# A change to a kernel

A Trainium2 kernel in raw Bass. Each change is traced through the code before it is run; then its result is given, and at the end why.

## The inputs

From the reference program:

~~~python
D_MODEL = 1024
BATCH = 1
SEQ = 256
DEPTH = 2
N_Q_HEADS = 8
N_KV_HEADS = 2
HEAD_DIM = 64
Q_GROUP = N_Q_HEADS // N_KV_HEADS
WINDOW = 128
BLOCK = 128
ROPE_THETA = 500000.0
ROT_DIM = HEAD_DIM // 4
ATTN_WIDTH = N_Q_HEADS * HEAD_DIM
KV_WIDTH = N_KV_HEADS * HEAD_DIM
NEG_INF = -1e30
CONV_WIDTH = D_MODEL // 2
CONV_K = 3
SSM_WIDTH = D_MODEL // 2
SSM_GROUP = 16
SSM_GROUPS = SSM_WIDTH // SSM_GROUP
SSM_STATE = 64
DT_MIN = 1e-3
DT_MAX = 1e-1
N_BRANCH = 3
GATE_WIDTH = N_BRANCH * D_MODEL
FFN_HIDDEN = -(-8 * D_MODEL // (3 * 256)) * 256
NORM_EPS = 1e-6
IN_SIZES = (ATTN_WIDTH, KV_WIDTH, KV_WIDTH, CONV_WIDTH, CONV_WIDTH, CONV_WIDTH, SSM_WIDTH, GATE_WIDTH)
IN_COLS = sum(IN_SIZES)
IN_SPLITS = tuple(int(v) for v in np.cumsum(IN_SIZES)[:-1])
EPS = 1e-6
CHUNK = 128
RET_HEADS = 4
RET_DK = 256
RET_DV = 512
RET_QK = RET_HEADS * RET_DK
RET_V = RET_HEADS * RET_DV
ROPE_BASE = 10000.0
SSD_INNER = 2 * D_MODEL
SSD_HEADDIM = 64
SSD_GROUPS = 4
SSD_STATE = 128
def setup_inputs(seed=0):
    out = dict(first_inputs(seed))
    for name, value in second_inputs(seed + 1).items():
        if name != "x":
            out[name + "_2"] = value
    return out
def setup_inputs(seed=0):
    import zlib
    import numpy as np
    out = dict(_drawn_inputs(seed))
    spreads = {}
    factors = {'b_gate': 5.222,
     'attn_sinks': 2.931,
     'ssm_a_re': 8.0,
     'ssm_b_re': 3.067,
     'ssm_b_im': 3.123,
     'ssm_c_re': 3.103,
     'ssm_c_im': 3.126,
     'conv_b_2': 2.879,
     'd_skip_2': 5.741,
     'ssd_norm_w_2': 3.835,
     'norm_ffn_w_2': 2.796,
     'final_norm_w_2': 2.89}
    for name, (base, spread) in spreads.items():
        noise = np.random.default_rng([zlib.crc32(name.encode()), seed]).standard_normal(out[name].shape)
        drawn = base * np.exp(spread * noise) if base else spread * noise
        out[name] = __import__('jax').numpy.asarray(drawn.astype(out[name].dtype))
    for name, factor in factors.items():
        out[name] = (out[name] * factor).astype(out[name].dtype)
    return out
~~~

## The kernel

This version passes the check below. Parts that the changes do not touch are left out, as marked.

~~~python
from contextlib import ExitStack
import concourse.bass as bass
from concourse import mybir
ALU = mybir.AluOpType
ACT = mybir.ActivationFunctionType
AX_X = mybir.AxisListType.X
F32 = mybir.dt.float32
F32R = mybir.dt.float32r
BF16 = mybir.dt.bfloat16
P = 128
T = 256
D = 1024
# ... lines 13 to 22 left out
HEADS, KV_HEADS, HD = 8, 2, 64
ROT = 16
# ... lines 25 to 43 left out
SH, SP_, SG = 32, 64, 4
NI = 16
XB = 24
TRI = 3 * P
# ... lines 48 to 54 left out
P1_N = _at
# ... lines 56 to 62 left out
P2_N = _at
C1 = {}
# ... lines 65 to 67 left out
    C1[_name] = (_at, _at + _n)
    _at += _n
C1_N = _at
# ... lines 71 to 75 left out
C2_N = _at
# ... lines 77 to 174 left out
def tasks2():
    after = {0: ("mean",), 1: ("roots",), 2: ("tok",), 3: ("h", 0), 4: ("h", 1), 5: ("h", 2), 6: ("h", 3), 7: ("lows",),
             8: ("plain",), 9: ("moved",), 10: ("dt",), 11: ("dt_copy",), 12: ("dt_rows",), 13: ("softplus",)}
    out = []
    for i in range(X20):
        out.append(("slab", i))
        if i in after:
            out.append(after[i])
        if i == 4:
            out.append(("values", 0))
        if i == 13:
            out.append(("dt_act",))
# ... lines 187 to 190 left out
    for n in range(XB):
        out.append(("slab", X20 + n))
        if n in ret:
            out.append(ret[n])
        if n == 19:
            out.append(("ret_rs", 0, 3))
    for b in range(NI):
        out.append(("slab", GR20 + b))
        if b == 0:
            out.append(ret[XB])
        if b == 2:
            out.append(("ret_rs", 3, 4))
        if b == 3:
            out.append(("dt_sums",))
        if b % 2:
            out.append(("xdt", b // 2))
    after = {}
    for b in range(NI):
        i = RO_S + 3 * (b // 2) + b % 2
        after.setdefault(i, []).extend([("sums", b)] if b % 2 == 0 else [])
        after.setdefault(i + 1, []).extend([("sums", b + 1)] if b % 2 == 0 else [])
        after.setdefault(i, []).append(("pair", b))
        after.setdefault(i + 1 + b % 2, []).extend([("pair_y", b), ("z_mul", b)])
        after.setdefault(i + 2 + b % 2, []).append(("z_sq", b))
        if b % 4 == 3:
            after.setdefault(i + 3, []).append(("z_a", b // 4))
            after.setdefault(i + (6 if b < NI - 1 else 5), []).append(("z_m", b // 4))
            after.setdefault(i + (7 if b < NI - 1 else 6), []).append(("z_rs", b // 4))
    for g in range(SG):
        after.setdefault(Z20 + 3 + 3 * g, []).append(("cb", g))
    for j, i in enumerate(Z_SLOTS):
        after.setdefault(i, []).append(("z_norm", j))
    for j, i in reversed(list(enumerate(Z_SLOTS))):
        after.setdefault(i + 1, []).insert(0, ("z_cast", j))
    after.setdefault(Z_SLOTS[-1] + 1, []).append(("z_low", NI - 1))
    for i in range(Z20, FI_S2):
        out += [("slab", i)] + after.get(i, [])
    return out
P_N = max(P1_N, P2_N)
C1_FIRST = C1["rope_c"][0]
def hybrid_kernel(nc, weights, x_t, p_d, c1_d, c2_d, decay_d, out_t):
    with ExitStack() as ctx:
        top = [16512]
        def place(name, shape, dtype=F32, at=None, lead=0):
            n = 4
            for v in shape[1:]:
                n *= v
            n += 4 * lead
            if at is None:
                at = top[0]
                top[0] += -(-n // 32) * 32
            assert at + n <= nc.sbuf_usable_end, (name, at + n)
            if lead:
                flat = nc.alloc_sbuf_tensor_at(name, [shape[0], n // 4], dtype, offset=at)
                return flat[:, lead:].rearrange("p (a b) -> p a b", a=shape[1])
            return nc.alloc_sbuf_tensor_at(name, shape, dtype, offset=at)
# ... lines 247 to 265 left out
        sel = place("sel", [P, SH], F32R)
        c1_at = top[0]
# ... lines 268 to 272 left out
        def in_arena(name, at, shape, dtype=F32, lead=0):
            return place(name, shape, dtype, arena + at, lead)
# ... lines 275 to 313 left out
        u4 = place("u4", [P, N1, 4, CH + 1], at=work_at)
# ... lines 315 to 319 left out
        soft = place("soft", [P, 10, 2, HEADS], at=work_at + 4160)
        qt = in_arena("qt", 0, [P, 2 * RH, T])
        kt = in_arena("kt", 8192, [P, 2 * RH, T])
        vr = in_arena("vr", 16384, [P, 2, NI * P])
        r_hi = in_arena("r_hi", 0, [P, NI, T], F32R)
        r_lo = in_arena("r_lo", 16384, [P, NI, T], F32R)
        sgs = in_arena("sgs", 16384, [P, KD, T])
        m_hi = in_arena("m_hi", 0, [P, KD, T], F32R)
        m_lo = in_arena("m_lo", 8192, [P, KD, T], F32R)
        rp = in_arena("rp", 32768, [P, 2, TRI])
        rdec = in_arena("rdec", 35840, [P, RH, TRI])
        lseg = in_arena("lseg", 41984, [P, 2, TRI])
        xs = in_arena("xs", 45056, [P, NI, T])
        xdt = in_arena("xdt", 61440, [P, 2, NI * P])
        sq2 = in_arena("sq2", 61440, [P, 4, T])
        sqz = in_arena("sqz", 35840, [P, 4, T])
        s_hi = in_arena("s_hi", 61440, [P, NI, T], F32R)
        yr = in_arena("yr", 77824, [P, NI, T])
        s_lo = in_arena("s_lo", 77824, [P, NI, T], F32R)
        zq = in_arena("zq", 32768, [P, T])
        mt = in_arena("mt", 94208, [P, 2, TRI])
# ... lines 341 to 347 stand in the diff
        sg = in_arena("sg", 107520, [P, 2, T])
        pr = in_arena("pr", 109568, [P, 2, T])
        dts = place("dts", [P, 12, 2, SH], at=norm_at)
        bc = place("bc", [P, 2, SG, T], at=work_at)
# ... lines 352 to 361 stand in the diff
        def par2(name, a=0, b=None):
            lo, hi = P2[name]
            return p2[:, lo + a:hi if b is None else lo + b]
        def con1(name):
            return c1[:, C1[name][0]:C1[name][1]]
        def con2(name):
            return c2[:, C2[name][0]:C2[name][1]]
        acc = [ctx.enter_context(nc.psum_tensor(f"acc{i}", [P, 512], F32)) for i in range(4)]
        mid = [ctx.enter_context(nc.psum_tensor(f"mid{i}", [P, 512], F32)) for i in range(4)]
        def sem(name):
            return ctx.enter_context(nc.semaphore(name))
# ... lines 373 to 394 left out
        v_m2 = sem("v_m2")
        logb_ok = sem("logb_ok")
        rootb_ok = sem("rootb_ok")
        v_normb = sem("v_normb")
        pe_tok = sem("pe_tok")
        a_tok = sem("a_tok")
# ... lines 401 to 407 stand in the diff
        sq_ok = sem("sq_ok")
        mean_ok = sem("mean_ok")
        log_ok = sem("log_ok")
        root_ok = sem("root_ok")
        hf_ok = sem("hf_ok")
        hhi_ok = sem("hhi_ok")
# ... lines 414 to 475 left out
        v_qk = sem("v_qk")
        a_dt = sem("a_dt")
        v_dt = sem("v_dt")
        pe_dt = sem("pe_dt")
        pe_xt = sem("pe_xt")
        v_xdt = sem("v_xdt")
        pe_cb = sem("pe_cb")
        v_cb = sem("v_cb")
        pe_bc = sem("pe_bc")
        a_l = sem("a_l")
        v_m = sem("v_m")
        pe_y2 = sem("pe_y2")
        v_ys = sem("v_ys")
        v_flo = sem("v_flo")
        v_gr = sem("v_gr")
        a_rhi = sem("a_rhi")
        v_pr = sem("v_pr")
        a_shi = sem("a_shi")
# ... lines 494 to 564 left out
        def _(pe):
            mm = nc.tensor.matmul
            def mean(at, which):
                pe.wait_ge(sum_ok, at.norm + which + 1)
                mm(mid[0][:, 0:T], con1("ones_d"), work[:, 2, :], start=True, stop=True).then_inc(mean_ok, 1)
            def last_mean(part):
# ... lines 571 to 573 left out
                else:
                    pe.wait_ge(sq_ok, Final.norm * KD + KD)
                    mm(mid[0][:, 0:T], con1("ones_d"), work[:, KD - 1, :], start=False, stop=True).then_inc(mean_ok, 1)
# ... lines 577 to 580 left out
            def gained_mean():
                pe.wait_ge(sumb_ok, 1)
                mm(mid[1][:, 0:T], con1("ones_d"), sqm[:, 2, :], start=True, stop=True).then_inc(meanb_ok, 1)
# ... lines 584 to 635 left out
            def slab_k8(at, i, t, need=None, hi=h_hi, lo=h_lo):
                weights_of(at, i)
                bank(at, t)
                products(at, i, acc[t % 4][:, 0:T], 0, P, range(KD), hi, lo, need=need).then_inc(used, 1)
# ... lines 640 to 652 left out
            def slab_k4(at, i, t, hi, lo, need=None):
                weights_of(at, i)
                bank(at, t)
                part_k4(at, i, t, range(4), hi, lo, need).then_inc(used, 1)
# ... lines 657 to 671 left out
            def slabs_long(at, i, t, n, blocks, hi, lo, need=None):
                bank(at, t)
                for m in range(n):
# ... lines 675 to 678 left out
                    products(at, i + m, acc[t % 4][:, 0:T], 0, P, ks, hi, lo, m == 0, m == n - 1, need).then_inc(used, 1)
# ... lines 680 to 787 left out
                    last = nc.tensor.transpose(mid[1][:, r * P:(r + 1) * P], vt[:, r * P:(r + 1) * P], con1("ident"))
                last.then_inc(pe_v, 1)
            def scores(at, h):
# ... lines 791 to 798 left out
                mm(dst[:, P:TRI], qk[rows, a, P:T], qk[rows, 4, :], start=True, stop=True).then_inc(pe_s, 1)
# ... lines 800 to 807 left out
                    last = nc.tensor.transpose(mid[1 + h % 2][:, j * P:(j + 1) * P], prob[:, h, j * P:(j + 1) * P], con1("ident"))
# ... lines 809 to 906 left out
            def ret_mean(at, h):
# ... lines 908 to 910 left out
                mm(mid[3][:, 0:T], con1("ones_i"), sq2[:, 0, :], start=True, stop=True).then_inc(pe_rm, 1)
            def dt(at):
                pe.wait_ge(v_dt, at.n * 4 + 1)
# ... lines 914 to 920 left out
            def dt_rows(at):
                pe.wait_ge(a_dt, at.n * 5 + 2)
# ... lines 923 to 926 left out
            def dt_sums(at):
                pe.wait_ge(consts2, 16)
                pe.wait_ge(v_dt, at.n * 4 + 3)
                pe.wait_ge(a_yr, at.n * 16 + 16)
                tri = con2("tri")
                la = dts[:, 8, :, :]
                a0 = 2 * SH
                mm(mid[0][:, a0:a0 + SH], tri[:, 0:P], la[:, 0, :], start=True, stop=True)
                mm(mid[0][:, a0 + SH:a0 + 2 * SH], tri[:, P:T], la[:, 0, :], start=True, stop=False)
                mm(mid[0][:, a0 + SH:a0 + 2 * SH], tri[:, T:TRI], la[:, 1, :], start=False, stop=True)
                for k in range(2):
                    rows = slice(SH * k, SH * k + SH)
                    mm(mid[0][rows, P:P + T], la[:, 0, :], tri[:, 0:T], start=True, stop=False, tile_position=(0, SH * k))
                    last = mm(mid[0][rows, T:P + T], la[:, 1, :], tri[:, T:TRI], start=False, stop=True,
                              tile_position=(0, SH * k))
                last.then_inc(pe_dt, 1)
            def turn_xs(at, m):
# ... lines 944 to 948 left out
                for b in range(2):
                    for r in range(2):
                        c = (2 * b + r) * P
                        last = nc.tensor.transpose(mid[1 + m % 2][:, c:c + P], xs[:, 2 * m + b, r * P:(r + 1) * P],
                                                   con1("ident"))
                last.then_inc(pe_xt, 1)
# ... lines 955 to 961 stand in the diff
                    pe.wait_ge(v_cb, at.n * 4 + g)
# ... lines 963 to 980 stand in the diff
                if b >= 2:
                    pe.wait_ge(v_ys, at.n * 16 + (b - 1))
                if b >= 7 and b % 4 == 3:
                    pe.wait_ge(v_zm, at.n * 4 + b // 4)
                dst = mid[2 + b % 2]
                for n in range(2):
                    h = 2 * b + n
                    rows = slice(SP_ * n, SP_ * n + SP_)
                    mm(dst[rows, 0:T], xdt[:, 0, h * SP_:(h + 1) * SP_], mt[:, n, 0:T], start=True, stop=False,
                       tile_position=(0, SP_ * n))
                    last = mm(dst[rows, P:T], xdt[:, 1, h * SP_:(h + 1) * SP_], mt[:, n, T:TRI],
                              start=False, stop=True, tile_position=(0, SP_ * n))
                last.then_inc(pe_y2, 1)
            def ssd_mean(at, g):
                pe.wait_ge(v_zsum, at.n * 4 + (g + 1))
                pe.wait_ge(v_ys, at.n * 16 + min(4 * g + 6, NI))
                mm(mid[3][:, 0:T], con1("ones_i"), zq[:, :], start=True, stop=True).then_inc(pe_zm, 1)
# ... lines 998 to 1067 left out
        def _(act):
            def split(at, i):
# ... lines 1070 to 1072 left out
                nc.scalar.copy(w_hi[:, slot, :], w_raw[:, slot, :]).then_inc(hi_done, 1)
# ... lines 1074 to 1079 left out
            def gained(at, second, b):
                gain = (par2 if second else par1)("g_ffn", b, b + 1)
                wait_x(act, at, second, 1, b)
                nc.scalar.activation(g_hi[:, b, :], x[:, b, :], ACT.Identity, scale=gain).then_inc(gain_hi, 1)
            def ln_exp():
                nc.scalar.preload_act_table_set("natural_log_exp_and_others")
            def roots_of(at, which):
                act.wait_ge(mean_ok, at.norm + (which + 1))
                nc.scalar.activation(root[:, :], mid[0][:, 0:T], ACT.Ln, bias=EPS).then_inc(log_ok, 1)
                act.wait_ge(log_ok, at.norm + (which + 1))
                nc.scalar.activation(rinv[:, :], root[:, :], ACT.Exp, scale=-0.5).then_inc(root_ok, 1)
            def middle_roots(at):
# ... lines 1092 to 1094 left out
                nc.scalar.activation(rinv[:, :], root[:, :], ACT.Exp, scale=-0.5).then_inc(root_ok, 1)
            def plain_roots():
                act.wait_ge(meanb_ok, 1)
                nc.scalar.activation(root[:, :], mid[0][:, 0:T], ACT.Ln, bias=EPS).then_inc(logb_ok, 1)
                act.wait_ge(logb_ok, 1)
                nc.scalar.activation(r1[:, :], root[:, :], ACT.Exp, scale=-0.5).then_inc(rootb_ok, 1)
            def cast_h(at, j):
                act.wait_ge(hf_ok, at.split * 4 + (j + 1))
                nc.scalar.copy(h_hi[:, 2 * j:2 * j + 2, :], work[:, 2 * j:2 * j + 2, :]).then_inc(hhi_ok, 1)
            def raw(gain, b):
                nc.scalar.activation(g_hi[:, b, :], x[:, b, :], ACT.Identity, scale=gain[:, b:b + 1]).then_inc(start_hi, 1)
            def residual(at, second, b):
# ... lines 1107 to 1111 left out
                if at.split + 1 == 2 * DEPTH:
                    nc.scalar.activation(xg[:, b, :], x[:, b, :], ACT.Identity, scale=con1("g_final")[:, b:b + 1]).then_inc(xg_ok, 1)
                if at.split + 1 == DEPTH:
                    nc.scalar.activation(sqm[:, b, :], x[:, b, :], ACT.Square, scale=con1("g_mid")[:, b:b + 1]).then_inc(sqm_ok, 1)
# ... lines 1116 to 1157 left out
            def prep(at):
                nc.scalar.activation(tiny[:, 0, :], par1("log_dt"), ACT.Exp).then_inc(a_prep, 1)
            def prep_c(at):
                act.wait_ge(v_prep, at.n * 3 + 1)
                nc.scalar.activation(tiny[:, 2, :], tiny[:, 1, :], ACT.Exp).then_inc(a_prep, 1)
                act.wait_ge(v_prep, at.n * 3 + 2)
                nc.scalar.activation(tiny[:, 26, :], tiny[:, 5, :], ACT.Sin).then_inc(a_prep, 1)
                nc.scalar.activation(tiny[:, 27, :], tiny[:, 6, :], ACT.Sin, bias=HALF_PI).then_inc(a_prep, 1)
# ... lines 1166 to 1178 left out
            def turned_copy(at, g):
                part, first = g // 4, 4 * (g % 4)
                act.wait_ge(pe_tr, at.n * 8 + (g + 1))
                nc.scalar.copy(bt[:, part, first:first + 4, :].rearrange("p a s -> p (a s)"), mid[g % 4][:, :]).then_inc(a_bt, 1)
# ... lines 1183 to 1197 left out
            def gelu(at):
                nc.scalar.preload_act_table(ACT.Gelu_apprx_tanh)
                for blk in range(N1):
# ... lines 1201 to 1204 left out
                    nc.scalar.copy(ys_hi[:, blk, :], ysg[:, blk, :]).then_inc(a_yshi, 1)
                nc.scalar.preload_act_table(ACT.Sigmoid)
            def probs(at, h):
# ... lines 1208 to 1210 left out
                nc.scalar.copy(probt[:, h % 2, :], mid[1 + h % 2][:, 0:TRI]).then_inc(a_pt, 1)
            def attended(at, a):
                act.wait_ge(pe_pv, at.n * 8 + (2 * a + 2))
                nc.scalar.copy(o_hi[:, a, :], mid[0][:, 0:T]).then_inc(a_ohi, 1)
            def first_slab(at, i):
# ... lines 1216 to 1226 left out
                elif i < G0:
# ... lines 1228 to 1232 left out
                    if part == 2:
                        wait_out(act, at, i)
                        nc.scalar.copy(cv_hi[:, b, :], cy[:, b % 2, :]).then_inc(a_chi, 1)
                elif i < CO0:
                    evac(at, i, i, gate[:, i - G0, :], bank[:, 0:T], ACT.Sigmoid, bias=par1("b_gate", i - G0, i - G0 + 1))
                elif GL0 <= i < AO0:
# ... lines 1239 to 1241 left out
                    nc.scalar.copy(yv_hi[:, a:a + 2, :], yv[:, a:a + 2, :]).then_inc(a_yvhi, 1)
# ... lines 1243 to 1245 left out
                elif SO0 <= i < MX0:
                    act.wait_ge(v_mg, at.n * 4 + (i - SO0 + 1))
                    a = 2 * (i - SO0)
                    nc.scalar.copy(h_hi[:, a:a + 2, :], work[:, a:a + 2, :]).then_inc(a_mhi, 1)
# ... lines 1250 to 1257 left out
            for b in range(KD // 2):
                nc.scalar.activation(xd[:, b, :], x[:, b, :], ACT.Identity, scale=gain1[:, b:b + 1]).then_inc(a_xd, 1)
# ... lines 1260 to 1262 left out
            def cast_x(j):
# ... lines 1264 to 1267 left out
                nc.scalar.copy(g_hi[:, 2 * j:2 * j + 2, :], xd[:, 2 * j:2 * j + 2, :]).then_inc(start_hi, 2)
# ... lines 1269 to 1281 left out
            for n in range(DEPTH):
                at = Layer(False, n)
                for task in tasks1(n):
# ... lines 1285 to 1298 left out
                    elif task[0] == "vt_copy":
                        act.wait_ge(pe_v, n + 1)
                        nc.scalar.copy(vrow[:, :, :], mid[1][:, 0:T]).then_inc(a_v, 1)
# ... lines 1302 to 1310 left out
            def values(at, c):
# ... lines 1312 to 1314 left out
                for r in range(2):
                    b = 2 * (c % 2) + r
                    nc.scalar.activation(vr[:, r, c * VCOLS:(c + 1) * VCOLS], acc[b][:, :], ACT.Identity,
                                         scale=rtok[:, r:r + 1]).then_inc(out[b], 2)
            def conv_silu(at, b):
                wait_out(act, at, X20 + b)
                dst = xs[:, b, :] if b < NI else bc[:, (b - NI) // SG, b % SG, :]
                nc.scalar.activation(dst, cv[:, b % 2, :], ACT.Silu).then_inc(a_xs, 1)
            def ret_out(at, h):
                act.wait_ge(pe_ry, at.n * 4 + (h + 1))
                for e in range(2):
                    nc.scalar.copy(yr[:, 4 * h + 2 * e:4 * h + 2 * e + 2, :], mid[e][:, :]).then_inc(a_yr, 1)
                    nc.scalar.activation(sq2[:, 2 * e:2 * e + 2, :], mid[e][:, :], ACT.Square).then_inc(a_yr, 1)
            def z_roots(at, g):
# ... lines 1329 to 1331 left out
                nc.scalar.activation(rr[:, g, :], rr[:, g, :], ACT.Exp, scale=-0.5).then_inc(a_zroot, 1)
            def roots(at, lo, hi):
                which = 0 if lo == 0 else 1
                ln_exp()
                act.wait_ge(v_rm, at.n * 4 + hi)
                nc.scalar.activation(rr[:, lo:hi, :], ms[:, lo:hi, :], ACT.Ln).then_inc(a_log2, 1)
                act.wait_ge(a_log2, at.n * 2 + (which + 1))
                nc.scalar.activation(rr[:, lo:hi, :], rr[:, lo:hi, :], ACT.Exp, scale=-0.5).then_inc(a_root2, 1)
            def dt_copy(at):
                act.wait_ge(pe_dt, at.n * 3 + 1)
                nc.scalar.copy(dth[0:SH, :], mid[1][0:SH, 0:T]).then_inc(a_dt, 1)
            def dt(at):
                act.wait_ge(v_dt, at.n * 4 + 2)
                nc.scalar.activation(dts[:, 2, :, :], dts[:, 1, :, :], ACT.Exp, scale=-1.0).then_inc(a_dt, 1)
                nc.scalar.activation(dts[:, 7, 0, :], par2("a_log"), ACT.Exp).then_inc(a_dt, 1)
# ... lines 1347 to 1354 stand in the diff
                    act.wait_ge(v_m, at.n * 16 + b)
                else:
# ... lines 1357 to 1364 stand in the diff
                if b >= 4:
                    act.wait_ge(v_zsum, at.n * 4 + b // 4)
                nc.scalar.activation(sqz[:, b % 4, :], xs[:, b, :], ACT.Square).then_inc(a_zsq, 1)
            def cast_r(at, b):
                act.wait_ge(v_gr, at.n * 16 + (b + 1))
                nc.scalar.copy(r_hi[:, b, :], pr[:, b % 2, :]).then_inc(a_rhi, 1)
            def cast_s(at, j):
                act.wait_ge(v_pr, at.n * 16 + (j + 1))
                nc.scalar.copy(s_hi[:, Z_ORDER[j], :], pr[:, j % 2, :]).then_inc(a_shi, 1)
            def second_slab(at, i):
# ... lines 1375 to 1378 left out
                elif X20 <= i < GR20:
# ... lines 1380 to 1384 left out
                    nc.scalar.activation(cv[:, b % 2, :], acc[i % 4][:, 0:T], ACT.Identity, scale=evac_conv,
                                         bias=par2("conv_b", b, b + 1)).then_inc(a_cv, 1)
# ... lines 1387 to 1412 left out
            for n in range(DEPTH):
                at = Layer(True, n)
                act.dma_start(rdec[:, :, :], decay_d).then_inc(decays, 16)
                for task in tasks2():
                    if task[0] == "slab":
                        second_slab(at, task[1])
                    elif task[0] == "roots":
# ... lines 1420 to 1423 left out
                        nc.scalar.copy(wdt_hi[:, :, :], par2("w_dt").rearrange("p (k h) -> p k h", k=KD)).then_inc(a_dt, 1)
# ... lines 1425 to 1429 left out
                    elif task[0] == "tok":
                        act.wait_ge(pe_tok, n + 1)
                        nc.scalar.copy(rtok[:, :], mid[2][:, 0:2]).then_inc(a_tok, 1)
# ... lines 1433 to 1457 left out
        def _(dve):
            tt, ts, stt = nc.vector.tensor_tensor, nc.vector.tensor_scalar, nc.vector.scalar_tensor_tensor
            copy = nc.vector.tensor_copy
            ADD, SUB, MUL, MAX, MIN = ALU.add, ALU.subtract, ALU.mult, ALU.max, ALU.min
# ... lines 1462 to 1468 left out
            def split(at, i):
                slot = i % RING
                dve.wait_ge(hi_done, at.slab + (i + 1))
                tt(w_lo[:, slot, :], w_raw[:, slot, :], w_hi[:, slot, :].bitcast(F32), SUB).then_inc(lo_v, 1)
            def gained(at, second, b):
# ... lines 1474 to 1476 left out
                stt(g_lo[:, b, :], x[:, b, :], gain, g_hi[:, b, :].bitcast(F32), MUL, SUB).then_inc(gain_lo, 1)
            def root_of(at, which):
                step = (at.norm + which) * 3
                dve.wait_ge(root_ok, at.norm + (which + 1))
                stt(rtmp[:, :], mid[0][:, 0:T], EPS, rinv[:, :], ADD, MUL).then_inc(v_norm, 1)
                dve.wait_ge(v_norm, step + 1)
                stt(rtmp[:, :], rtmp[:, :], -0.5, rinv[:, :], MUL, MUL).then_inc(v_norm, 1)
                dve.wait_ge(v_norm, step + 2)
                stt(rinv[:, :], rtmp[:, :], 1.5, rinv[:, :], ADD, MUL).then_inc(v_norm, 1)
            def wait_root(at, which):
                dve.wait_ge(v_norm, (at.norm + which) * 3 + 3)
            def scaled_x(at, gain, dst, j):
                stt(dst[:, 2 * j, :], x[:, 2 * j, :], gain[:, 2 * j:2 * j + 1], rinv[:, :], MUL, MUL)
                stt(dst[:, 2 * j + 1, :], x[:, 2 * j + 1, :], gain[:, 2 * j + 1:2 * j + 2], rinv[:, :], MUL, MUL).then_inc(hf_ok, 1)
            def scaled_first(j):
                a = slice(2 * j, 2 * j + 2)
                tt(work[:, a, :], xd[:, a, :], rinv[:, :].unsqueeze(1).to_broadcast([P, 2, T]), MUL).then_inc(hf_ok, 1)
            def low_h(at, j):
                dve.wait_ge(hhi_ok, at.split * 4 + (j + 1))
                a = slice(2 * j, 2 * j + 2)
                tt(h_lo[:, a, :], work[:, a, :], h_hi[:, a, :].bitcast(F32), SUB).then_inc(h_ok, 1)
            def raw(split_n, gain, b):
                dve.wait_ge(start_hi, split_n * KD + (b + 1))
                stt(g_lo[:, b, :], x[:, b, :], gain[:, b:b + 1], g_hi[:, b, :].bitcast(F32), MUL, SUB).then_inc(start_lo, 1)
# ... lines 1501 to 1525 left out
            def middle_mean():
                dve.wait_ge(meanb_ok, 1)
                ts(m2[:, :], mid[0][:, 0:T], EPS, EPS, ADD, MUL).then_inc(v_m2, 1)
                dve.wait_ge(v_m2, 1)
                tt(m2[:, :], m2[:, :], mid[1][:, 0:T], ADD).then_inc(v_m2, 1)
            def middle_root(at):
# ... lines 1532 to 1535 left out
                stt(rtmp[:, :], rtmp[:, :], -0.5, rinv[:, :], MUL, MUL).then_inc(v_norm, 1)
                dve.wait_ge(v_norm, step + 2)
                stt(rinv[:, :], rtmp[:, :], 1.5, rinv[:, :], ADD, MUL).then_inc(v_norm, 1)
            def plain_root():
                dve.wait_ge(rootb_ok, 1)
                stt(rtmp[:, :], mid[0][:, 0:T], EPS, r1[:, :], ADD, MUL).then_inc(v_normb, 1)
                dve.wait_ge(v_normb, 1)
                stt(rtmp[:, :], rtmp[:, :], -0.5, r1[:, :], MUL, MUL).then_inc(v_normb, 1)
                dve.wait_ge(v_normb, 2)
                stt(r1[:, :], rtmp[:, :], 1.5, r1[:, :], ADD, MUL).then_inc(v_normb, 1)
# ... lines 1546 to 1556 left out
            def ffn(at, second, own=None):
# ... lines 1558 to 1563 left out
                def pair(now, first):
                    for b in range(2):
# ... lines 1566 to 1581 left out
                        copy(f_hi[:, k, :], f_prod[:, b:b + 1, :]).then_inc(ff_hi, 1)
# ... lines 1583 to 1721 left out
            def power(at, own, p):
# ... lines 1723 to 1725 left out
                lo, hi = P1["b_re"][0], P1["b_im"][1]
# ... lines 1727 to 1759 left out
            def rot(at, own, j):
# ... lines 1761 to 1774 left out
                tt(flat[1], flat[1], tm[:, 0, :], SUB).then_inc(dve_step, 1)
# ... lines 1776 to 1810 left out
            def maxima(at, own):
# ... lines 1812 to 1815 left out
                tt(soft[:, 4, :, :], sinks, soft[:, 1, :, :], SUB).then_inc(v_max, 1)
# ... lines 1817 to 1826 left out
            def attended(at, a):
                dve.wait_ge(a_ohi, at.n * 4 + (a + 1))
                tt(o_lo[:, a, :], mid[0][:, 0:T], o_hi[:, a, :].bitcast(F32), SUB).then_inc(v_olo, 1)
            def gelu(at):
                for blk in range(N1):
                    dve.wait_ge(a_yshi, at.n * N1 + (blk + 1))
                    tt(ys_lo[:, blk, :], ysg[:, blk, :], ys_hi[:, blk, :].bitcast(F32), SUB).then_inc(v_yslo, 1)
            def conv_lo(at, b):
                dve.wait_ge(a_chi, at.n * 4 + (b + 1))
                tt(cv_lo[:, b, :], cy[:, b % 2, :], cv_hi[:, b, :].bitcast(F32), SUB).then_inc(v_clo, 1)
            def first_slab(at, own, i):
# ... lines 1838 to 1844 left out
                elif C0 <= i < G0:
                    b, part = (i - C0) // 3, (i - C0) % 3
                    if part == 1:
# ... lines 1848 to 1855 left out
                        ts(y, zpad[:, 8:8 + T], w[2], None, MUL).then_inc(dve_step, 1)
                        dve.wait_ge(dve_step, own.next())
                        stt(y, zpad[:, 7:7 + T], w[1], y, MUL, ADD).then_inc(dve_step, 1)
                        dve.wait_ge(dve_step, own.next())
                        stt(y, zpad[:, 6:6 + T], w[0], y, MUL, ADD).then_inc(dve_step, 1)
# ... lines 1861 to 1874 left out
                elif AO0 <= i < MX0:
# ... lines 1876 to 1886 left out
                    else:
                        tt(work[:, mine, :], work[:, mine, :], add, ADD).then_inc(v_mg, 1)
                        dve.wait_ge(a_mhi, at.n * 4 + (n + 1))
                        tt(h_lo[:, mine, :], work[:, mine, :], h_hi[:, mine, :].bitcast(F32), SUB).then_inc(v_mlo, 1)
                elif GL0 <= i < AO0:
# ... lines 1892 to 1896 left out
                    tt(yv_lo[:, mine, :], yv[:, mine, :], yv_hi[:, mine, :].bitcast(F32), SUB).then_inc(v_yvlo, 1)
# ... lines 1898 to 1909 left out
            for b in range(KD // 2, KD):
                ts(xd[:, b, :], x[:, b, :], gain1[:, b:b + 1], None, MUL).then_inc(v_xd, 1)
            prep_c(start, own)
            split(start, DIRECT)
            for j in range(4):
# ... lines 1915 to 1919 left out
                tt(g_lo[:, 2 * j:2 * j + 2, :], xd[:, 2 * j:2 * j + 2, :], g_hi[:, 2 * j:2 * j + 2, :].bitcast(F32),
                   SUB).then_inc(start_lo, 2)
# ... lines 1922 to 1927 left out
            for n in range(DEPTH):
                at = Layer(False, n)
                for task in tasks1(n):
# ... lines 1931 to 1973 left out
                        maxima(at, own)
                    elif task[0] == "normalize":
                        normalize(at, own)
                    elif task[0] == "gelu_lo":
                        gelu(at)
                    elif task[0] == "pv_lo":
# ... lines 1980 to 1989 stand in the diff
                wait_used(dve, at, i)
                first, second = acc[(i - 1) % 4][:, 0:T], acc[i % 4][:, 0:T]
                t0, t1 = rp[:, 0, 0:T], rp[:, 1, 0:T]
                tt(dst[:, 2 * h, :], first, con2("cos"), MUL)
                tt(t0, second, con2("sin"), MUL)
                tt(dst[:, 2 * h + 1, :], first, con2("sin"), MUL).then_inc(out[(i - 1) % 4], 1)
                tt(t1, second, con2("cos"), MUL).then_inc(out[i % 4], 1)
                wait_out(dve, at, i)
                tt(dst[:, 2 * h, :], dst[:, 2 * h, :], t0, SUB)
                tt(dst[:, 2 * h + 1, :], dst[:, 2 * h + 1, :], t1, ADD).then_inc(v_qk, 1)
                dve.wait_ge(v_qk, at.n * 8 + ((i - Q20) // 2 + 1))
            def conv(at, own, i):
# ... lines 2002 to 2004 left out
                for j in (1, 2, 3):
                    w = par2("conv_w", (3 - j) * XB + b, (3 - j) * XB + b + 1)
                    op = stt(y[:, j:T], bank[:, 0:T - j], w, y[:, j:T], MUL, ADD)
# ... lines 2008 to 2011 left out
            def dt(at, own):
                dve.wait_ge(pe_dt, at.n * 3 + 2)
                tt(dts[:, 0, :, :], mid[0][:, 0:2 * SH].rearrange("p (r h) -> p r h", r=2),
                   par2("dt_b").unsqueeze(1).to_broadcast([P, 2, SH]), ADD).then_inc(dve_step2, 1)
                dve.wait_ge(dve_step2, own.next())
                stt(dts[:, 1, :, :], dts[:, 0, :, :], -1.0, dts[:, 0, :, :], MUL, MAX).then_inc(v_dt, 1)
                dve.wait_ge(a_dt, at.n * 5 + 4)
                e, s, s2, q = (dts[:, k, :, :] for k in (2, 3, 4, 5))
                ts(s, e, 2.0, None, ADD).then_inc(dve_step2, 1)
# ... lines 2021 to 2027 left out
                ts(q, s2, 1.0 / 17, None, MUL).then_inc(dve_step2, 1)
                for k in range(15, 1, -2):
                    dve.wait_ge(dve_step2, own.next())
                    stt(q, q, 1.0 / k, s2, ADD, MUL).then_inc(dve_step2, 1)
                dve.wait_ge(dve_step2, own.next())
                stt(q, q, 1.0, s, ADD, MUL).then_inc(dve_step2, 1)
                dve.wait_ge(dve_step2, own.next())
                tt(q, q, q, ADD).then_inc(dve_step2, 1)
                dve.wait_ge(dve_step2, own.next())
                stt(dts[:, 6, :, :], dts[:, 0, :, :], 0.0, q, MAX, ADD).then_inc(dve_step2, 1)
                dve.wait_ge(dve_step2, own.next())
                stt(dts[:, 8, :, :], dts[:, 6, :, :], -1.0, dts[:, 7, 0, :].unsqueeze(1).to_broadcast([P, 2, SH]),
                    MUL, MUL).then_inc(v_dt, 1)
            def dt_sums(at):
                dve.wait_ge(pe_dt, at.n * 3 + 3)
                dve.wait_ge(a_dt, at.n * 5 + 5)
# ... lines 2044 to 2051 stand in the diff
                    dve.wait_ge(decays, at.n * 16 + 16)
                elif h >= 2:
                    dve.wait_ge(pe_ry, at.n * 4 + (h - 1))
                tt(rp[:, h % 2, :], mid[2][:, 0:TRI], rdec[:, h, :], MUL).then_inc(v_rp, 1)
            def newton(own, m, root_):
                tt(m, m, root_, MUL).then_inc(dve_step2, 1)
                dve.wait_ge(dve_step2, own.next())
                stt(m, m, -0.5, root_, MUL, MUL).then_inc(dve_step2, 1)
                dve.wait_ge(dve_step2, own.next())
                stt(root_, m, 1.5, root_, ADD, MUL).then_inc(dve_step2, 1)
# ... lines 2062 to 2069 left out
            def z_sum(at, own, g):
                dve.wait_ge(a_zsq, at.n * 16 + (4 * g + 4))
                squares_sum(own, sqz, zq[:, :], v_zsum)
            def roots(at, own, lo, hi):
                dve.wait_ge(a_root2, at.n * 2 + (1 if lo == 0 else 2))
                newton(own, ms[:, lo:hi, :], rr[:, lo:hi, :])
            def turned_xs(at, m):
                dve.wait_ge(pe_xt, at.n * 8 + (m + 1))
                for b in range(2):
                    blk = 2 * m + b
                    last = tt(xdt[:, :, blk * P:(blk + 1) * P].rearrange("p r (h c) -> p r h c", h=2),
                              mid[1 + m % 2][:, b * T:(b + 1) * T].rearrange("p (r h c) -> p r h c", r=2, h=2),
                              dts[:, 6, :, 2 * blk:2 * blk + 2].unsqueeze(3).to_broadcast([P, 2, 2, SP_]), MUL)
# ... lines 2083 to 2096 stand in the diff
                    MUL, ADD).then_inc(v_ys, 1)
            def z_mul(at, b):
                wait_out(dve, at, Z20 + b)
                dve.wait_ge(v_ys, at.n * 16 + (b + 1))
                tt(xs[:, b, :], xs[:, b, :], yr[:, b, :], MUL).then_inc(v_z, 1)
            def z_norm(at, j):
# ... lines 2103 to 2105 left out
                stt(pr[:, j % 2, :], xs[:, blk, :], par2("norm", blk, blk + 1), rr[:, blk // 4, :], MUL, MUL).then_inc(v_pr, 1)
                if j:
                    z_low(at, j - 1)
            def z_low(at, j):
                blk = Z_ORDER[j]
                dve.wait_ge(a_shi, at.n * 16 + (j + 1))
                tt(s_lo[:, blk, :], pr[:, j % 2, :], s_hi[:, blk, :].bitcast(F32), SUB).then_inc(v_slo, 1)
# ... lines 2113 to 2115 left out
            def low_r(at, b):
                dve.wait_ge(a_rhi, at.n * 16 + (b + 1))
                tt(r_lo[:, b, :], pr[:, b % 2, :], r_hi[:, b, :].bitcast(F32), SUB).then_inc(v_flo, 1)
            def second_slab(at, own, i):
# ... lines 2120 to 2146 left out
                elif SO_S + KD <= i < WO_S:
                    n, part = (i - SO_S - KD) // 2, (i - SO_S) % 2
                    if part == 1:
# ... lines 2150 to 2158 left out
                        copy(m_hi[:, n, :], work[:, n, :]).then_inc(dve_step2, 1)
                        dve.wait_ge(dve_step2, own.next())
                        tt(m_lo[:, n, :], work[:, n, :], m_hi[:, n, :].bitcast(F32), SUB).then_inc(v_mlo2, 1)
# ... lines 2162 to 2170 left out
            for n in range(DEPTH):
                at = Layer(True, n)
                for task in tasks2():
# ... lines 2174 to 2189 left out
                    elif task[0] == "lows":
                        for j in range(4):
                            low_h(at, j)
                        dve.wait_ge(a_dt, at.n * 5 + 1)
                        tt(wdt_lo[:, :, :], par2("w_dt").rearrange("p (k h) -> p k h", k=KD), wdt_hi[:, :, :].bitcast(F32),
                           SUB).then_inc(v_dt, 1)
# ... lines 2196 to 2205 left out
                    elif task[0] == "ret_m":
                        dve.wait_ge(pe_rm, at.n * 4 + (task[1] + 1))
                        ts(ms[:, task[1], :], mid[3][:, 0:T], EPS, None, ADD).then_inc(v_rm, 1)
# ... lines 2209 to 2222 left out
                    elif task[0] == "z_m":
                        dve.wait_ge(pe_zm, at.n * 4 + (task[1] + 1))
                        ts(ms[:, task[1], :], mid[3][:, 0:T], EPS, None, ADD).then_inc(v_zm, 1)
# ... lines 2226 to 2237 left out
            for j in range(4):
                pair = slice(2 * j, 2 * j + 2)
                tt(work[:, pair, :], xg[:, pair, :], rinv[:, :].unsqueeze(1).to_broadcast([P, 2, T]), MUL).then_inc(hf_ok, 1)
def kernel(x, norm_mix, w_in, b_gate, attn_sinks, w_attn_o, conv_w, w_conv_o, ssm_a_re, ssm_a_im, ssm_b_re, ssm_b_im,
# ... lines 2242 to 2274 left out
    at = 0
# ... lines 2276 to 2283 left out
    for n in range(DEPTH):
# ... lines 2285 to 2301 left out
        def put(name, value):
            lo, hi = P1[name]
# ... lines 2304 to 2325 left out
    for n in range(DEPTH):
# ... lines 2327 to 2343 left out
        def put2(name, value):
            lo, hi = P2[name]
# ... lines 2346 to 2356 left out
    def put_c1(name, value):
        lo, hi = C1[name]
# ... lines 2359 to 2368 left out
    rope_c, rope_s = np.ones((HD, T), f32), np.zeros((HD, T), f32)
    rope_c[:ROT] = np.tile(np.cos(ang).T, (2, 1))
    rope_s[:ROT] = np.tile(np.sin(ang).T, (2, 1))
    put_c1("rope_c", np.tile(rope_c, (2, 1)))
# ... lines 2373 to 2384 left out
    tri = np.concatenate([i <= j, np.ones((P, P), bool), i <= j], axis=1)
# ... lines 2386 to 2398 left out
    args = [nc.dram_tensor(name, a.shape, mybir.dt.from_np(a.dtype), kind="ExternalInput").ap() for name, a in ins.items()]
    args.append(nc.dram_tensor("out_d", (P, KD, T), F32, kind="ExternalOutput").ap())
# ... lines 2401 to 2404 left out
~~~

## The check

Each version is built for the chip and then run in the instruction-level simulator with its race detector on. The run must end, and the outputs must be finite and agree with the reference within bounds. A version can fail by a data race, a semaphore race, a deadlock, NaN or inf, wrong values, a read of memory that it has not written, or a refusal by the build. The simulator fills memory that was never written with NaN and refuses most reads of bytes that still belong to an earlier tile.

## Change 1, to the kernel above

~~~diff
--- before.py
+++ after.py
@@ -341,7 +341,7 @@
         wdt_hi = in_arena("wdt_hi", 94208, [P, KD, SH], F32R)
         wdt_lo = in_arena("wdt_lo", 95232, [P, KD, SH], F32R)
         cv = in_arena("cv", 97280, [P, 2, T])
-        sums = in_arena("sums", 97280, [P, TRI], F32R)
+        sums = in_arena("sums", 97280, [P, T], F32R)
         dth = in_arena("dth", 99328, [P, T])
         ms = in_arena("ms", 99328, [P, 4, T])
         rr = in_arena("rr", 103424, [P, 4, T])
@@ -352,10 +352,7 @@
         c2 = place("c2", [P, C2_N], at=c1_at + 4 * C1["rope_c"][0])
         p2 = p1
         cbm = place("cbm", [P, SG, TRI], at=p_at + 4 * P2_N)
-        above_at = c1_at + 4 * (C1["rope_c"][0] + C2_N)
-        above = place("above", [P, P], BF16, at=above_at)
-        unit = place("unit", [P, P], BF16, at=above_at + 2 * P)
-        assert P2_N + SG * TRI <= P1_N and C2_N + P <= C1_N - C1["rope_c"][0]
+        assert P2_N + SG * TRI <= P1_N and C2_N <= C1_N - C1["rope_c"][0]
         def par1(name, a=0, b=None):
             lo, hi = P1[name]
             return p1[:, lo + a:hi if b is None else lo + b]
@@ -401,7 +398,7 @@
         consts2 = sem("consts2")
         decays = sem("decays")
         params = sem("params")
-        v_above = sem("v_above")
+        v_sel = sem("v_sel")
         pad_ok = sem("pad_ok")
         xg_ok = sem("xg_ok")
         stored = sem("stored")
@@ -955,7 +952,6 @@
             def c_times_b(at, g):
                 if g == 0:
                     pe.wait_ge(consts2, 16)
-                    pe.wait_ge(v_above, 1)
                     pe.wait_ge(a_xs, at.n * XB + XB)
                     pe.wait_ge(v_dt, at.n * 4 + 4)
                 else:
@@ -963,18 +959,16 @@
                 mm(mid[0][:, 0:T], bc[:, 0, g, 0:P], bc[:, 1, g, :], start=True, stop=True)
                 mm(mid[0][:, T:TRI], bc[:, 0, g, P:T], bc[:, 1, g, P:T], start=True, stop=True).then_inc(pe_cb, 1)
             def sums_of_pair(at, b):
-                if b:
-                    pe.wait_ge(a_l, at.n * 16 + b)
-                else:
+                if b >= 2:
+                    pe.wait_ge(a_l, at.n * 16 + (b - 1))
+                elif b == 0:
+                    pe.wait_ge(v_sel, 1)
                     pe.wait_ge(v_cb, at.n * 4 + 4)
                     pe.wait_ge(v_xdt, at.n * 8 + 8)
                     pe.wait_ge(v_dt, at.n * 4 + 4)
                 for n in range(2):
                     pick = sel[:, 2 * b + n:2 * b + n + 1].to_broadcast([P, P])
-                    mm(mid[n][:, 0:TRI], pick, sums[:, :], start=True, stop=False)
-                for n in range(2):
-                    for lo in (0, T):
-                        last = mm(mid[n][:, lo:lo + P], unit[:, :], above[:, :], start=False, stop=lo == T)
+                    last = mm(mid[b % 2][:, n * T:(n + 1) * T], pick, sums[:, :], start=True, stop=True)
                 last.then_inc(pe_bc, 1)
             def ssd_values(at, b):
                 pe.wait_ge(v_m, at.n * 16 + (b + 1))
@@ -1347,8 +1341,7 @@
             def dt_sums(at):
                 act.wait_ge(pe_dt, at.n * 3 + 3)
                 act.wait_ge(a_xs, at.n * XB + XB)
-                nc.scalar.copy(sums[0:2 * SH, 0:T], mid[0][0:2 * SH, P:P + T])
-                nc.scalar.copy(sums[0:2 * SH, T:TRI], mid[0][0:2 * SH, T:P + T]).then_inc(a_dt, 1)
+                nc.scalar.copy(sums[0:2 * SH, :], mid[0][0:2 * SH, P:P + T]).then_inc(a_dt, 1)
             def pair(at, b):
                 act.wait_ge(pe_bc, at.n * 16 + (b + 1))
                 if b:
@@ -1357,8 +1350,9 @@
                     act.wait_ge(v_dt, at.n * 4 + 4)
                 for n in range(2):
                     h = 2 * b + n
-                    nc.scalar.activation(lseg[:, n, 0:T], mid[n][:, 0:T], ACT.Exp, bias=dts[:, 9, 0, h:h + 1])
-                    last = nc.scalar.activation(lseg[:, n, T:TRI], mid[n][:, T:TRI], ACT.Exp, bias=dts[:, 9, 1, h:h + 1])
+                    upto = mid[b % 2][:, n * T:(n + 1) * T]
+                    nc.scalar.activation(lseg[:, n, 0:T], upto, ACT.Exp, bias=dts[:, 9, 0, h:h + 1])
+                    last = nc.scalar.activation(lseg[:, n, T:TRI], upto[:, P:T], ACT.Exp, bias=dts[:, 9, 1, h:h + 1])
                 last.then_inc(a_l, 1)
             def z_square(at, b):
                 act.wait_ge(v_z, at.n * 16 + (b + 1))
@@ -1980,10 +1974,9 @@
                         attended(at, task[1])
                 ffn(at, False, own)
             dve.wait_ge(consts2, 16)
-            copy(unit[:, :], con1("ident"))
             nc.vector.memset(sel[2 * SH:P, :].bitcast(F32), 0.0)
-            tt(sel[0:2 * SH, :], con1("ident")[0:2 * SH, 0:SH], con1("ident")[0:2 * SH, SH:2 * SH], ADD)
-            ts(above[:, :], con2("tri")[:, 0:P], -1.0, 1e30, ADD, MUL).then_inc(v_above, 1)
+            tt(sel[0:2 * SH, :], con1("ident")[0:2 * SH, 0:SH], con1("ident")[0:2 * SH, SH:2 * SH],
+               ADD).then_inc(v_sel, 1)
             def turned(at, own, i):
                 dst = qt if i < K20 else kt
                 h = (i - (Q20 if i < K20 else K20)) // 2
@@ -2044,8 +2037,7 @@
                 nc.vector.memset(sums[2 * SH:P, :].bitcast(F32), 0.0)
                 ts(dts[:, 9, :, :], mid[0][:, 2 * SH:4 * SH].rearrange("p (r h) -> p r h", r=2), -1.0, None, MUL)
                 lo = sums[SH:2 * SH, :]
-                tt(lo[:, 0:T], mid[0][SH:2 * SH, P:P + T], lo[:, 0:T].bitcast(F32), SUB)
-                tt(lo[:, T:TRI], mid[0][SH:2 * SH, T:P + T], lo[:, T:TRI].bitcast(F32), SUB).then_inc(v_dt, 1)
+                tt(lo, mid[0][SH:2 * SH, P:P + T], lo.bitcast(F32), SUB).then_inc(v_dt, 1)
             def ret_scores(at, h):
                 dve.wait_ge(pe_rs, at.n * 4 + (h + 1))
                 if h == 0:
@@ -2083,14 +2075,15 @@
                 last.then_inc(v_xdt, 1)
             def c_times_b(at, g):
                 dve.wait_ge(pe_cb, at.n * 4 + (g + 1))
-                copy(cbm[:, g, :], mid[0][:, 0:TRI]).then_inc(v_cb, 1)
+                tt(cbm[:, g, :], mid[0][:, 0:TRI], con2("tri"), MUL).then_inc(v_cb, 1)
             def pair(at, b):
                 dve.wait_ge(a_l, at.n * 16 + (b + 1))
                 if b:
                     dve.wait_ge(pe_y2, at.n * 16 + b)
                 else:
                     dve.wait_ge(v_cb, at.n * 4 + 4)
-                tt(mt[:, :, :], lseg[:, :, :], cbm[:, b // 4, :].unsqueeze(1).to_broadcast([P, 2, TRI]), MUL).then_inc(v_m, 1)
+                both = cbm[:, b // 4, :].unsqueeze(1).to_broadcast([P, 2, TRI])
+                stt(mt[:, :, :], lseg[:, :, :], 1.0, both, MIN, MUL).then_inc(v_m, 1)
             def pair_y(at, b):
                 dve.wait_ge(pe_y2, at.n * 16 + (b + 1))
                 stt(xs[:, b, :], xs[:, b, :], par2("d_skip", b, b + 1), mid[2 + b % 2][:, 0:T],
~~~

### Trace

1. Hunks in order.
- `sums` shrinks from `[P, TRI]` to `[P, T]`, arena offset 97280.
- The bf16 tiles `above` and `unit` go, and the assert loses its `+ P`.
- Semaphore `v_above` becomes `v_sel`.
- PE `c_times_b` loses its `v_above` wait.
- PE `sums_of_pair` puts both heads in `mid[b % 2]`, columns `n*T:(n+1)*T`, with the wait on `a_l` relaxed and no mask matmuls.
- ACT `dt_sums` makes one copy instead of two.
- ACT `pair` reads `mid[b % 2]`.
- The DVE setup drops `unit` and `above`, and the increment moves to the `sel` add.
- DVE `dt_sums` makes one subtraction.
- DVE `c_times_b` multiplies by `con2("tri")`.
- DVE `pair` uses `stt` with MIN and MUL.

2. Shape of `sums`. ACT copies `mid[0][0:64, P:P + T]`, 256 columns, into `sums[0:64, :]`, also 256. DVE clears rows 64:128 and makes rows 32:64 the remainder, `tt(lo, mid[0][SH:2 * SH, P:P + T], lo.bitcast(F32), SUB)`. All 128 rows and 256 columns are written before PE reads them. The old columns T:TRI copied PSUM columns 256:384, which are times 128:256; those values are now `sums[:, P:T]`. No printed line still reads `sums` beyond 256. The subtraction has one PSUM input and one SBUF input, and writes SBUF, which is legal.

3. Counts. ACT `dt_sums` had one increment of `a_dt` on its second copy and now has one on its only copy. The value is still `n*5+5`, which DVE awaits before reading the copied rows. DVE still adds one to `v_dt`, reaching `n*4+4`. Both agree with the waits.

4. `sel` and `v_sel`. Is the memset of rows 64:128 covered by an increment on the next instruction? VectorE's queue is strict FIFO, and the Trainium skill's VectorE page describes a DRAIN after each op, though warning that this is no visibility fence for a same-engine dependent read. Here the reader is PE, and it waits on the completion of the later add, not of the memset. PE first reads `sel` in `sums_of_pair(0)`, long after: its waits on `v_dt`, `v_xdt` and `v_cb` all follow DVE completions issued after that memset. The count 1 is monotone, so n = 1 passes too. Row h and row 32+h each select column h, so the high and low parts are added.

5. `c_times_b` without `v_above`. It multiplies `bc` slices only and never touched `above` or `unit`. Waits on `a_xs` and `v_dt` remain and free `mid[0]` from both `dt_sums` readers. Closed by `pe.wait_ge(v_dt, at.n * 4 + 4)`.

6. Bank use by hand. `mid[i]` is `[P, 512]` F32, one bank. Pair 0 writes `mid[0]` columns 0:256 and 256:512. Each is a complete matmul with `start=True, stop=True`. The second one's start clears the bits of the whole bank, not the data, and nothing accumulates afterwards, so head 0's result stays. The width 256 is within 512.

7. Waits for the banks.
- b = 0: waits `v_cb` 4, which frees `mid[0]`, and `v_xdt` 8, which frees `mid[1]` and `mid[2]` of the `xs` transposes.
- b = 1: no new wait. `mid[1]` was already freed by b = 0's waits on the same PE stream, while ACT may be reading `mid[0]`, another bank.
- b = 2: `a_l >= 1`, so pair 0 has left `mid[0]`.
- b = 9: `a_l >= 8`, pair 7 has left `mid[1]`; pair 8 may still read `mid[0]`.
- b = 15: `a_l >= 14`, pair 13 has left `mid[1]`.
For n = 1 the offset 16 is included. Is `a_l >= b-1` enough when both ACT instructions per head read the bank? The increment is on the last of four activations, and ScalarE is strict FIFO, so it is. `ssd_values` uses `mid[2 + b % 2]` and `ssd_mean` uses `mid[3]`: no overlap.

8. Order of tasks. For even b, slot i holds `sums b`, `pair b`; slot i+1 holds `sums b+1`, `pair_y b`, then `pair b+1`; slot i+3 holds `pair_y b+1` before `sums b+2`. At b = 2 PE waits `a_l >= 1` after `ssd_values(1)` already needed `v_m >= 2`, itself needing `a_l >= 2`. No cycle appears. `pe_bc` rises once per pair and ACT waits b+1; running one ahead harms nothing since the other bank is used.

9. Reuse after the last pair. `pe_y2` 16 depends on `v_m` 16 and so on `a_l` 16; PE's `ssd_values(15)` therefore orders all ACT reads of `mid[0]` and `mid[1]` before later PE writes.

10. `lseg` and `mt`. ACT overwrites `lseg` only after `v_m >= b`, and DVE overwrites `mt` only after `pe_y2 >= b`. Both survive. `upto[:, P:T]` holds times 128:256 for head n, matching `lseg[:, n, T:TRI]` with bias row block 1.

11. The mask. `tri` is `[i <= j, ones, i <= j]`, with i the partition (source) and j the target time. The removed expression `(tri - 1) * 1e30` blocked exactly the zeros of `tri`. Now `cbm` carries those zeros. DVE waited for `consts2` 16 before the loop, and PE's `dt_sums` reads the same `tri` in both layers, so it stays resident. PSUM times SBUF is legal on VectorE, and `cbm` keeps its size and place.

12. Overflow. Cumulative sums of negative `la` fall, so where i > j the exponent is positive, perhaps above 88 after 127 steps, and `Exp` may give +inf in `lseg`. DVE computes `(lseg min 1.0) * cbm`: inf becomes 1, times 0 is 0. No inf times 0 is formed, since MIN precedes MUL. Where i <= j the exact exponent is at most 0, so the clamp at 1 removes only rounding excess. An intermediate inf is possible; the stated check demands finite outputs, yet whether the simulator objects to an inf on the way is not shown. The values of `a_log` and `dt_b` are left out.

13. Operand form of the new `stt`: scalar 1.0, one broadcast 3-D input, both in SBUF from partition 0. `dt` already uses `stt` with a broadcast input, and both inputs start in the same quadrant.

14. Removed tiles. `unit` and `above` have no remaining printed reader or writer, and `c2` and `cbm` keep their addresses; the looser assert follows from the stricter one that held.

15. Weighing. Banks, counts and shapes all close. The riskiest new access is PE writing `mid[b % 2]` while ACT works one pair behind, closed by `pe.wait_ge(a_l, at.n * 16 + (b - 1))`. The remaining doubt is the transient inf in `lseg`, neutralised for values by `MIN, MUL`. The forecast is a pass.

Verdict before the run: it passes the check (chance of passing: 83 in 100).

### Result

The version produced NaN or inf.

~~~text
NonfiniteError: dt.float32@mid0_set+128:[[512, 128], [1, 128]]_acted has 1 nonfinite elements, 0.006103515625%
~~~

## Trying a fix

Step 12 named the transient inf. `mid0_set+128` with 128 columns is `upto[:, P:T]` of the first head of an even pair; its `Exp` returned 1 nonfinite element, before `MIN` could act. A repair must bound the exponent before `Exp`.

~~~diff
--- before.py
+++ after.py
@@ -400,4 +400,5 @@
         params = sem("params")
         v_sel = sem("v_sel")
+        a_fall = sem("a_fall")
         pad_ok = sem("pad_ok")
         xg_ok = sem("xg_ok")
@@ -1352,7 +1353,10 @@
                     h = 2 * b + n
                     upto = mid[b % 2][:, n * T:(n + 1) * T]
-                    nc.scalar.activation(lseg[:, n, 0:T], upto, ACT.Exp, bias=dts[:, 9, 0, h:h + 1])
-                    last = nc.scalar.activation(lseg[:, n, T:TRI], upto[:, P:T], ACT.Exp, bias=dts[:, 9, 1, h:h + 1])
-                last.then_inc(a_l, 1)
+                    nc.scalar.activation(lseg[:, n, 0:T], upto, ACT.Relu, scale=-1.0, bias=dts[:, 9, 0, h:h + 1])
+                    last = nc.scalar.activation(lseg[:, n, T:TRI], upto[:, P:T], ACT.Relu, scale=-1.0,
+                                                bias=dts[:, 9, 1, h:h + 1])
+                last.then_inc(a_fall, 1)
+                act.wait_ge(a_fall, at.n * 16 + (b + 1))
+                nc.scalar.activation(lseg[:, :, :], lseg[:, :, :], ACT.Exp, scale=-1.0).then_inc(a_l, 1)
             def z_square(at, b):
                 act.wait_ge(v_z, at.n * 16 + (b + 1))
@@ -2036,5 +2040,5 @@
                 dve.wait_ge(a_dt, at.n * 5 + 5)
                 nc.vector.memset(sums[2 * SH:P, :].bitcast(F32), 0.0)
-                ts(dts[:, 9, :, :], mid[0][:, 2 * SH:4 * SH].rearrange("p (r h) -> p r h", r=2), -1.0, None, MUL)
+                ts(dts[:, 9, :, :], mid[0][:, 2 * SH:4 * SH].rearrange("p (r h) -> p r h", r=2), 1.0, None, MUL)
                 lo = sums[SH:2 * SH, :]
                 tt(lo, mid[0][SH:2 * SH, P:P + T], lo.bitcast(F32), SUB).then_inc(v_dt, 1)
~~~

`Relu` now stores the fall from source to target, never below 0, so `Exp` with scale -1.0 stays at or below 1. Where i <= j the exponent is unchanged. `a_fall` orders the in-place `Exp` after all four writes, and `a_l` still rises once per pair. New risks are the extra semaphore, a left-out reader of `dts[:, 9]` expecting the old sign, and a fault hidden behind the stop; all look small. Chance of passing: 86 in 100.

The patched version passed the check.

The run confirms that with `Relu` before `Exp` the check passes, both in the sign of `dts[:, 9, :, :]` and in the `a_fall` count; the patched version was not run on a chip. The fault is cured and the shared bank and the mask in `cbm` stay. The price is a fifth activation and a wait per pair. That no left-out line reads `dts[:, 9]` was a guess. `MIN` with 1.0 is now redundant.

## Why change 1 failed

The deciding rule is that a non-finite result of an activation is refused, also on the way: the message names the result of an activation, not an output. Before the change `above` protected these lines: it added -1e30 in PSUM before `Exp` wherever i > j, so those entries became 0. By the code's arithmetic a chip would likely be unharmed (not run): an inf or a large saturated value becomes 1 under `MIN`, then 0.

The trace in hindsight. Step 12 went wrong. It found the place and the mechanism, then closed on the final product, saying that "whether the simulator objects to an inf on the way is not shown". The check lists "NaN or inf" among the failures, apart from "wrong values" and without limiting it to the outputs, so finite outputs alone could not settle the doubt. Step 15 repeated the slip with "neutralised for values by `MIN, MUL`", which answers wrong values and leaves the failure by NaN or inf open.

Step 12 named the size of the exponent, "perhaps above 88 after 127 steps", but the verdict gave it little weight. The new `MIN` with 1.0 matters only where `Exp` exceeds 1, so values above 1 were expected under the diagonal. Sums over up to 127 steps made overflow a serious risk even though the inputs' magnitudes are not printed.

The recount of steps 2, 3, 6 and 7 holds, and the patched version passes with those shapes, counts and bank waits left as they were.

To carry over. When a mask or clamp moves from before an `Exp` to after it, bound the exponent at the masked positions: under a check that rejects non-finite values on the way, a later minimum and a zero factor do not excuse an overflow in the activation itself.
